# A change to a kernel

A Trainium2 kernel in raw Bass. Each change is traced through the code before it is run; then its result is given, and at the end why.

## The inputs

From the reference program:

~~~python
D_MODEL = 2048
BATCH = 1
SEQ = 256
DEPTH = 1
CHUNK = 64
EPS = 1e-6
ATTN_HEADS = 16
ATTN_KV_HEADS = 2
ATTN_HEAD_DIM = 64
ATTN_GROUP = ATTN_HEADS // ATTN_KV_HEADS
ATTN_WIDTH = ATTN_HEADS * ATTN_HEAD_DIM
ATTN_KV_WIDTH = ATTN_KV_HEADS * ATTN_HEAD_DIM
WINDOW = 128
WINDOW_CHUNKS = WINDOW // CHUNK
HG_WIDTH = D_MODEL - ATTN_WIDTH
HG_EXPAND = 128
HG_HEADS = HG_WIDTH // HG_EXPAND
HG_KEY_DIM = HG_EXPAND
HG_VAL_DIM = HG_WIDTH // HG_HEADS
HG_KEY_WIDTH = HG_HEADS * HG_KEY_DIM
D_MIX = ATTN_WIDTH + HG_WIDTH
D_FF = 5632
CONV_WIDTH = 3
SPLIT_SIZES = (ATTN_WIDTH, ATTN_KV_WIDTH, ATTN_KV_WIDTH, HG_KEY_WIDTH, HG_KEY_WIDTH, HG_WIDTH, HG_WIDTH)
SPLIT_POINTS = tuple(int(s) for s in np.cumsum(SPLIT_SIZES)[:-1])
D_IN_PROJ = int(sum(SPLIT_SIZES))
kernel_name = "hybrid_swa_hgrn2_convffn"
_drawn_inputs = setup_inputs
def setup_inputs(seed: int = 0) -> dict:
    key = jax.random.key(seed)
    ks = jax.random.split(key, 16)
    nrm = jax.random.normal
    return {
        "x": nrm(ks[0], (BATCH, SEQ, D_MODEL), jnp.float32),
        "attn_norm": 1.0 + 0.02 * nrm(ks[1], (DEPTH, D_MODEL), jnp.float32),
        "w_in": nrm(ks[2], (DEPTH, D_MODEL, D_IN_PROJ), jnp.float32) * D_MODEL ** -0.5,
        "q_norm": 1.0 + 0.02 * nrm(ks[3], (DEPTH, ATTN_HEAD_DIM), jnp.float32),
        "k_norm": 1.0 + 0.02 * nrm(ks[4], (DEPTH, ATTN_HEAD_DIM), jnp.float32),
        "attn_sinks": 0.5 * nrm(ks[5], (DEPTH, ATTN_HEADS), jnp.float32),
        "hg_lb_logits": 0.5 * nrm(ks[6], (DEPTH + 1, HG_KEY_WIDTH), jnp.float32),
        "hg_norm": 1.0 + 0.02 * nrm(ks[7], (DEPTH, HG_VAL_DIM), jnp.float32),
        "w_out": nrm(ks[8], (DEPTH, D_MIX, D_MODEL), jnp.float32) * D_MIX ** -0.5,
        "ffn_norm": 1.0 + 0.02 * nrm(ks[9], (DEPTH, D_MODEL), jnp.float32),
        "w_ffn_up": nrm(ks[10], (DEPTH, D_MODEL, 2 * D_FF), jnp.float32) * D_MODEL ** -0.5,
        "ffn_conv_w": nrm(ks[11], (DEPTH, CONV_WIDTH, 2 * D_FF), jnp.float32) * CONV_WIDTH ** -0.5,
        "ffn_conv_b": 0.01 * nrm(ks[12], (DEPTH, 2 * D_FF), jnp.float32),
        "w_ffn_down": nrm(ks[13], (DEPTH, D_FF, D_MODEL), jnp.float32) * D_FF ** -0.5,
    }
def setup_inputs(seed=0):
    import zlib
    import numpy as np
    out = dict(_drawn_inputs(seed))
    spreads = {}
    factors = {'attn_norm': 3.967,
     'q_norm': 8.0,
     'k_norm': 8.0,
     'attn_sinks': 8.0,
     'hg_norm': 6.236,
     'ffn_norm': 11.593,
     'ffn_conv_b': 24.499}
    for name, (base, spread) in spreads.items():
        noise = np.random.default_rng([zlib.crc32(name.encode()), seed]).standard_normal(out[name].shape)
        drawn = base * np.exp(spread * noise) if base else spread * noise
        out[name] = __import__('jax').numpy.asarray(drawn.astype(out[name].dtype))
    for name, factor in factors.items():
        out[name] = (out[name] * factor).astype(out[name].dtype)
    return out
~~~

## The kernel

This version passes the check below. Parts that the changes do not touch are left out, as marked.

~~~python
import concourse.bass as bass
from concourse import mybir
from contextlib import ExitStack
F32 = mybir.dt.float32
F32R = mybir.dt.float32r
I32 = mybir.dt.int32
ACT = mybir.ActivationFunctionType
ALU = mybir.AluOpType
AX = mybir.AxisListType.X
P = 128
D_MODEL, SEQ, CHUNK = 2048, 256, 64
EPS = 1e-6
HEADS, KV_HEADS, HEAD_DIM = 16, 2, 64
HG_HEADS, HG_DIM = 8, 128
D_FF, CONV = 5632, 3
KT = D_MODEL // P
KT_FF = D_FF // P
TT = SEQ // P
RING = 4
HALF_UNIT = 512
FREE = 1
BANK_PAIRS = 2
GC = 256
GT = 512
Q_GROUPS = HEADS * HEAD_DIM // GC
PAIRS = HG_HEADS // 2
COL_Q, COL_KV = 0, HEADS * HEAD_DIM
COL_HQ = COL_KV + 2 * KV_HEADS * HEAD_DIM
COL_HF = COL_HQ + HG_HEADS * HG_DIM
COL_HI = COL_HF + HG_HEADS * HG_DIM
COL_HG = COL_HI + HG_HEADS * HG_DIM
BLOCK = 4
LEVELS = [4, 8, 16, 32, 64]
MASKED_LEVELS = LEVELS[:-1]
NARROW = 32
NL = len(LEVELS)
HALF = P // 2
UP_GROUPS = D_FF // GC
OUT_GROUPS = D_MODEL // GT
COLUMN_TILES = [slice(0, HALF), slice(HALF, P)]
NARROW_TILES = [slice(k, k + NARROW) for k in range(0, P, NARROW)]
CHUNKS = KT // 4
Q_F0 = 1 + Q_GROUPS
QUADS_OUT = KT // 8
Q_OUT = Q_F0 + 4 * PAIRS
Q_UP = Q_OUT + QUADS_OUT * OUT_GROUPS
# ... lines 47 to 53 stand in the diff
EIGHT_AT = [[at for at, kind in enumerate(pattern) if kind != "S"] for pattern in PATTERNS]
RESIDENT_SUMS = 14
PARKED_SUMS = SEVENS - RESIDENT_SUMS
LAST_PARKED_TURN = 7
FIRST_PARKED_TURN = LAST_PARKED_TURN - PARKED_SUMS + 1
SEVEN_ORDER = [*range(FIRST_PARKED_TURN), *range(RESIDENT_SUMS, SEVENS), *range(FIRST_PARKED_TURN, RESIDENT_SUMS)]
LAST_SUM_IN_DRAM = [SEVEN_ORDER[turn] for turn in range(SEVENS) if turn % 3]
K_PAIR_AT = [[SEVEN_ORDER[SEVEN_AT[pair].index(at)] if at in SEVEN_AT[pair] else SEVENS + EIGHT_AT[pair].index(at)
# ... lines 62 to 68 stand in the diff
def slots_in_turn():
    slot_of, turn = [None] * OLD_RING, 0
    for kind in KINDS[OLD_RING:]:
        if kind in "CD":
            slot_of.append(SMALL_SLOT)
        else:
            slot_of.append(turn % SMALL_SLOT)
            turn += 1
    return slot_of
SLOT_OF = slots_in_turn()
HI_SLOTS = 2
SUM_STEP = (8, 3)
FIRST_SUM_UNIT, SUM_PAUSES = 20, [(30, 38), (110, 120)]
SCRATCH = 1024
G_OUT = 0
G_UP = G_OUT + OUT_GROUPS
G_DOWN = G_UP + 2 * UP_GROUPS
KEYS = 2 * P
PENALTIES = 12
FAR = -1e34
ROW = P * 4
EXP_MAX = 2.0 ** 62
FORGET_MIN = 2.0 ** -63
def hybrid_layer(nc, x, attn_norm, w_in, q_norm, k_norm, sinks, lb_logits, hg_norm, w_out,
                 ffn_norm, w_up, conv_w, conv_b, w_down, out):
    ctx = ExitStack()
    with ctx:
        def sb(name, shape, dt=F32):
            return ctx.enter_context(nc.sbuf_tensor(name, shape, dt))
        def sem(name):
            return ctx.enter_context(nc.semaphore(name))
        def align_next(name):
            start = nc.sbuf_base + -nc.sbuf_base % 32
            if start % ROW:
                sb(name, [P, (-start % ROW) // 4])
        align_next("ahead_of_tiles")
        more_start = nc.sbuf_base
        sb("more_sums", [P, 14 * 256])
        xt = sb("xt", [P, TT, D_MODEL])
        xt_region = [nc.sbuf_base - TT * D_MODEL * 4, nc.sbuf_base]
        hs = sb("hs", [P, KT, 2 * SEQ], F32R)
        hs_region = [nc.sbuf_base - KT * 2 * SEQ * 4, nc.sbuf_base]
        raw = sb("raw", [P, RING, 1024])
        w_hi = sb("w_hi", [P, RING, 1024], F32R)
        w_lo = sb("w_lo", [P, RING, 1024], F32R)
        consts_start = nc.sbuf_base
        neg_sink = sb("neg_sink", [P, HEADS])
        sink = sb("sink", [P, HEADS])
        eps = sb("eps", [P, 1])
        N_SMALL = 2 * HG_HEADS + 3 + 2 * KT
        N_CONV = 2 * D_FF // P
        cols = sb("cols", [P, N_SMALL + (1 + CONV) * N_CONV])
        lb = sb("lb", [P, HG_HEADS])
        one_lb = sb("one_lb", [P, HG_HEADS])
        lb_t = sb("lb_t", [P, 4, HG_HEADS])
        qk_gain = sb("qk_gain", [P, 1])
        q_eps = sb("q_eps", [P, TT])
        q_scale = sb("q_scale", [P, 2, TT, 2])
        ss = sb("ss", [P, TT])
        ss_part = sb("ss_part", [P, TT, OUT_GROUPS])
        x_rms_row = sb("x_rms_row", [P, SEQ])
        neg_ss = sb("neg_ss", [P, TT])
        o_ss = sb("o_ss", [P, TT * 2])
        partial_of_p7 = nc.alloc_sbuf_tensor_at("partial_of_p7", [P, GT], F32, offset=consts_start)[:, :]
        assert consts_start + GT * 4 <= nc.sbuf_base
        X_GAIN = [0, KT]
        LB = 2 * KT
        Q_GAIN = LB + 2 * HG_HEADS
        K_GAIN = Q_GAIN + 1
        HG_GAIN = Q_GAIN + 2
        C_BIAS = N_SMALL
        def conv_col(tap):
            return N_SMALL + (1 + tap) * N_CONV
        def region(name, size):
            align_next("ahead_of_" + name)
            sb(name, [P, size // 4])
            return [nc.sbuf_base - size, nc.sbuf_base]
        def sb_at(place, name, shape, dt=F32):
            size = 4
            for n in shape[1:]:
# ... lines 149 to 236 left out
        parked = nc.dram_tensor("x2_parked", (SEQ, D_MODEL), F32)
# ... lines 238 to 342 left out
        def is_seven(pair, at):
            return PATTERNS[pair][at] == "S"
# ... lines 345 to 349 left out
        def fourth_sums_loaded(q):
            n = sum(last_sum_in_dram(m) and SLOT_OF[m] == SLOT_OF[q] for m in range(OLD_RING, q + 1))
            return 16 * n
        def piece_number(q, piece):
            return Q_DOWN * RING + 2 * q + "ab".index(piece)
        def parts_of(q):
            return "xyz" if is_seven(*divmod(q, QUADRUPLES)) else "ab"
        def part_number(q, part):
            return Q_DOWN * RING + sum(len(parts_of(n)) for n in range(q)) + parts_of(q).index(part)
        def last_part_in(q, piece, same_place, blocks):
            last = []
            for n in range(*blocks(q, piece).indices(7)):
                users = [part_number(m, p) for m in range(OLD_RING, q) if same_place(m) for p in parts_of(m)
# ... lines 363 to 368 left out
        def hi_part_before(q, piece):
            return last_part_in(q, piece, lambda m: m % HI_SLOTS == q % HI_SLOTS, blocks_of)
        LAST_OLD = part_number(OLD_RING - 1, "b")
        def last_old_in(units):
            return max(n for n in range(LAST_OLD - RING + 1, LAST_OLD + 1) if n % RING in units)
# ... lines 374 to 392 left out
        def hi_slot(q, piece):
            return hi_slots[q % HI_SLOTS][:, blocks_of(q, piece), :]
# ... lines 395 to 398 left out
        def down_loads(q, piece):
            n = sum(2 if is_seven(*divmod(m, QUADRUPLES)) and piece == "a" else 1 for m in range(OLD_RING, q + 1)
# ... lines 401 to 432 left out
        def _(sp):
# ... lines 434 to 481 left out
            with sp.Fori(0, UP_GROUPS) as g:
                load_channels(g * 2 + Q_UP, w_up_v, g * GC)
                load_channels(g * 2 + Q_UP + 1, w_up_v, g * GC + D_FF)
            def fetch_sums(pair):
                if pair == 0:
                    sp.wait_ge(gated_lo, UP_GROUPS)
# ... lines 488 to 509 left out
            def wait_for_slot(q, part):
# ... lines 511 to 513 left out
                elif SLOT_OF[q] == 2:
                    wait_until_used(sp, last_old_in({"a": (0, 1), "x": (0, 1), "y": (1, 2), "z": (2,), "b": (2, 3)}[part]))
                elif SLOT_OF[q] == SMALL_SLOT and part == "b":
# ... lines 517 to 537 left out
            for q in range(OLD_RING):
                load_old(q)
            wait_until_used(sp, Q_DOWN * RING - 1)
            sp.wait_ge(sums_added, 16 * (2 * SEVENS + len(LAST_SUM_IN_DRAM)))
            for pair in range(COLUMN_PAIRS):
                for at in range(QUADRUPLES):
                    if q_of(pair, at) < OLD_RING:
# ... lines 545 to 628 left out
        def _(act):
# ... lines 630 to 634 left out
            def make_hi(quad, i):
                act.wait_ge(loaded[i], loads_until(quad) * 16)
                act.wait_ge(units_used, quad * RING + i + 1)
                act.copy(w_hi[:, i, :], raw[:, i, :]).then_inc(units_hi, 1)
# ... lines 639 to 717 left out
            def copy_halves(quad, n, banks):
# ... lines 719 to 721 left out
                elif n <= Q_GROUPS:
# ... lines 723 to 828 left out
            def f_slot_of_next(j, quad, last=False):
                act.wait_ge(units_used, (quad + 1) * RING)
                for t in range(TT):
                    done = act.activation(V[:, t, :], bank_ig[j][t][:, OF_I], ACT.Identity, scale=ss[:, t:t + 1])
                done.then_inc(v_made, 1)
                act.wait_ge(silu_q, j + 1)
                act.wait_ge(negated, 1)
                for t in range(TT):
                    done = act.activation(SG[:, t * GC:(t + 1) * GC], bank_ig[j][t][:, OF_G], ACT.Exp,
                                          scale=neg_ss[:, t:t + 1])
                done.then_inc(sg_exp, 1)
                make_hi(quad + 1, 0)
                sigmoid_rest(j * 3 + 2)
                make_hi(quad + 1, 1)
                act.wait_ge(o_made, j + 1)
                for n in range(TT * 2):
                    done = act.activation(SQ[:, n * P:(n + 1) * P], bank_o[:, n * P:(n + 1) * P], ACT.Square,
                                          accum_out=o_ss[:, n:n + 1])
                done.then_inc(o_squared, 1)
                act.wait_ge(o_squared, j + 1)
                act.activation(o_ss[:, :], o_ss[:, :], ACT.Ln, scale=1.0 / HG_DIM, bias=eps[:, :])\
                    .then_inc(o_ln, 1)
                act.wait_ge(o_ln, j + 1)
                act.activation(o_ss[:, :], o_ss[:, :], ACT.Exp, scale=-0.5).then_inc(o_rs, 1)
                make_hi(quad + 1, 2)
                if not last:
                    copy_halves(quad, Q_GROUPS + 2 * j + 2, banks_f[j + 1])
                make_hi(quad + 1, 3)
            q_slot(0, Q_F0 + 1, attention_ends=True)
            for j in range(PAIRS - 1):
                i_slot(j, j * 4 + Q_F0 + 2)
                g_slot(j, j * 4 + Q_F0 + 3)
                f_slot_of_next(j, j * 4 + Q_F0 + 4)
                q_slot(j + 1, j * 4 + Q_F0 + 5)
            i_slot(PAIRS - 1, Q_OUT - 2)
            g_slot(PAIRS - 1, Q_OUT - 1)
            f_slot_of_next(PAIRS - 1, Q_OUT, last=True)
            hg_mix_hi(PAIRS - 1)
            def second_norm(n):
                act.wait_ge(groups_evacuated, G_OUT + n + 1 + BANK_PAIRS)
                c = slice(n * GT, (n + 1) * GT)
                for t in range(TT):
                    second_hi_round(n, t, (CHUNKS + n) * TT + t, bank[4 + t])
                for t in range(TT):
                    act.activation(squares[:, t, c], xt[:, t, c], ACT.Square,
                                   accum_out=ss_part[:, t, n:n + 1]).then_inc(x_squared, 1)
                act.dma_start(parked_v[:, :, c], xt[:, :, c]).then_inc(x2_parked, 16)
            for i in range(RING):
                make_hi(Q_OUT + 2, i)
            for n in range(1, OUT_GROUPS):
                make_hi(Q_OUT + 2 * n + 1, 0)
                second_norm(n - 1)
                for i in range(1, RING):
                    make_hi(Q_OUT + 2 * n + 1, i)
                for i in range(RING):
                    make_hi(Q_OUT + 2 * n + 2, i)
            make_hi(Q_UP + 1, 0)
            second_norm(OUT_GROUPS - 1)
            make_hi(Q_UP + 1, 1)
            act.wait_ge(x_summed, 2)
            for t in range(TT):
                inverse_rms(t, TT + t)
            act.preload_act_table_set("silu_and_others")
            make_hi(Q_UP + 1, 2)
            spread_row(1)
            make_hi(Q_UP + 1, 3)
            def last_tap(n, ab, g):
                act.wait_ge(groups_evacuated, n + BANK_PAIRS + G_UP + 1)
                for c in range(2):
                    col = g * 2 + ab * (N_CONV // 2) + c
                    act.activation(C[:, ab, c, :], U[:, c, 2:SEQ + 2], ACT.Identity,
                                   scale=cols[:, bass.ds(col + conv_col(2), 1)],
                                   bias=cols[:, bass.ds(col + C_BIAS, 1)]).then_inc(tap2, 1)
            def a_work(g, quad):
                make_hi(quad, 0)
                act.wait_ge(ab_made, g + FREE)
                last_tap(g * 2, 0, g)
                make_hi(quad, 1)
                act.wait_ge(tap0, g * 4 + 2)
                a = C[:, 0, :, :].rearrange("p c t -> p (c t)")
                act.activation(a, a, ACT.Silu).then_inc(silu_a, 1)
                for i in range(2, RING):
                    make_hi(quad, i)
            def b_work(g, quad):
                make_hi(quad, 0)
                last_tap(g * 2 + 1, 1, g)
                make_hi(quad, 1)
                make_hi(quad, 2)
                act.wait_ge(ab_made, g + 1 + FREE)
                act.copy(gated[:, bass.ds(g * 2, 2), 0:SEQ], C[:, 1, :, :]).then_inc(gated_hi, 1)
                make_hi(quad, 3)
            def hi_of_sums(g):
                blocks = C[:, 1, :, :].rearrange("p c (t m) -> p (c t) m", t=TT)
                if g == 7:
                    act.wait_ge(x2_parked, 16 * OUT_GROUPS)
                if g > RESIDENT_SUMS:
                    act.wait_ge(sum_parked, 16 * (g - RESIDENT_SUMS))
                act.wait_ge(s_made, g + 1)
                act.copy(gated[:, 2 * g, P:2 * P], blocks[:, 0, :])
                act.copy(s_tiles[g][0][:, :, :], blocks[:, 1:4, :]).then_inc(s_rounded, 1)
            def park_sums(g):
                act.wait_ge(s_split, g + 1)
                act.dma_start(sums_in_dram_v[:, g - RESIDENT_SUMS, :, :], at_the_end.bitcast(F32))\
                    .then_inc(sum_parked, 16)
            for g in range(SEVENS + 1):
                a_work(g, g * 2 + Q_UP + 2)
                if g > RESIDENT_SUMS:
                    park_sums(g - 1)
                b_work(g, g * 2 + Q_UP + 3)
                if g < SEVENS:
                    hi_of_sums(g)
            with act.Fori(SEVENS + 1, UP_GROUPS - 1) as g:
                a_work(g, g * 2 + Q_UP + 2)
                b_work(g, g * 2 + Q_UP + 3)
            a_work(UP_GROUPS - 1, Q_DOWN)
            act.wait_ge(sum_parked, 16 * PARKED_SUMS)
            b_work(UP_GROUPS - 1, Q_DOWN + 1)
            def hi_of(pair, at):
                q = q_of(pair, at)
                for part in parts_of(q):
                    if part == "z":
                        act.wait_ge(sums_of_block_made, seven_of(pair, at) + 1)
                        if last_sum_in_dram(q):
                            act.wait_ge(fourth_loaded[SLOT_OF[q]], fourth_sums_loaded(q))
                    else:
                        wait_for_down(act, q, {"x": "a", "y": "b"}.get(part, part))
                    if q == OLD_RING:
                        of_raw = last_old_in({"x": (0, 1), "y": (1, 2), "z": (2, 3)}[part])
                        act.wait_ge(units_split, of_raw + 1 + RING)
                    elif q == OLD_RING + 1:
                        if part == "x":
                            act.wait_ge(units_split, last_old_in((3,)) + 1 + RING)
                        wait_until_used(act, last_old_in({"x": (0,), "y": (1,), "z": (2,)}[part]))
                    else:
                        wait_until_used(act, hi_part_before(q, part))
                    copied = act.copy(hi_slot(q, part), raw_of(q, part))
                    if part != "y":
                        copied.then_inc(units_hi, 1)
                    if (q, part) in MERGE_BEHIND:
                        copy_partial(MERGE_BEHIND.index((q, part)))
            def copy_partial(pair):
                wait_until_used(act, part_number(q_of(pair, SEVEN_AT[pair][-1]), "z"))
                act.copy(partial, bank_p1(pair)[:, :]).then_inc(partial_copied, 1)
            for pair in range(COLUMN_PAIRS):
                for at in range(QUADRUPLES):
                    if q_of(pair, at) >= OLD_RING:
                        hi_of(pair, at)
                    if pair == 1 and at == 1:
                        act.wait_ge(out_added, 4)
                        for t in range(TT):
                            act.dma_start(out_pair_v[:, t, :, 0, :],
                                          x2[:, t, :].rearrange("p (b m) -> p b m", b=2)).then_inc(stored, 16)
            for n, (b, t) in enumerate(LAST_BANKS[:-1]):
                act.wait_ge(out_added, 4 + n + 1)
                act.dma_start(out_v[:, t, out_columns(1, b)], x2[:, t, b * GT:(b + 1) * GT]).then_inc(stored, 16)
            for n, half in enumerate((FIRST_HALF, SECOND_HALF)):
                c = out_columns(1, 1)
                act.wait_ge(out_added, 8 + n)
                act.dma_start(out_v[:, 1, c.start + half.start:c.start + half.stop],
                              x2[:, 1, GT + half.start:GT + half.stop]).then_inc(stored, 16)
            act.wait_ge(stored, 16 * (TT + len(LAST_BANKS) + 1))
        @block.vector
        def _(dve):
            def make_lo(quad, i):
                dve.wait_ge(units_hi, quad * RING + i + 1)
                dve.tensor_tensor(w_lo[:, i, :], raw[:, i, :], w_hi[:, i, :].bitcast(F32), ALU.subtract)\
                    .then_inc(units_split, 1)
            def evacuate(group, n, units, dst):
                dve.wait_ge(units_used, units + RING)
                b0, b1 = pair_of(group)
                dve.tensor_reduce(dst[:, 0, :], b0[:, :].rearrange("p (h t) -> p t h", h=2), AX, ALU.add)
                dve.tensor_reduce(dst[:, 1, :], b1[:, :].rearrange("p (h t) -> p t h", h=2), AX, ALU.add)\
                    .then_inc(u_summed, 1)
                dve.wait_ge(u_summed, n + 1)
                dve.tensor_tensor(dst, dst, x_rms_row[:, :].rearrange("p (c t) -> p c t", c=1)
                                  .broadcast_to([P, 2, SEQ]), ALU.mult).then_inc(groups_evacuated, 1)
            def second_lo_round(k, t, n, out_b):
                dve.wait_ge(h_hi, n + 1)
                for i in range(4):
                    col = X_GAIN[1] + 4 * k + i
                    tokens = slice(t * P, (t + 1) * P)
                    last = dve.scalar_tensor_tensor(hs[:, 4 * k + i, SEQ + t * P:SEQ + (t + 1) * P],
                                                    out_b[:, i * P:(i + 1) * P], cols[:, col:col + 1],
                                                    hs[:, 4 * k + i, tokens].bitcast(F32),
                                                    ALU.mult, ALU.subtract)
                last.then_inc(h_lo, 1)
            def low_parts_of_x(n, tokens):
                for i in range(2):
                    tile = 2 * n + i
                    last = dve.scalar_tensor_tensor(hs[:, tile, SEQ + tokens.start:SEQ + tokens.stop],
                                                    bank_x[n][:, i * SEQ + tokens.start:i * SEQ + tokens.stop],
                                                    cols[:, X_GAIN[0] + tile:X_GAIN[0] + tile + 1],
                                                    hs[:, tile, tokens].bitcast(F32),
                                                    ALU.mult, ALU.subtract)
                return last
            def first_lo(n):
                dve.wait_ge(h_hi, n + 1)
                low_parts_of_x(n, slice(P if n == 0 else 0, SEQ)).then_inc(h_lo, 1)
            def take(quad, src, dst):
                dve.wait_ge(units_used, (quad + 2) * RING)
                dve.tensor_tensor(dst, src[:, :].rearrange("p (a t) -> p a t", a=2),
                                  x_rms_row[:, :].rearrange("p (a t) -> p a t", a=1).broadcast_to([P, 2, SEQ]),
                                  ALU.mult).then_inc(w_in_taken, 1)
            def take_halves(n, banks, dst):
                add_halves(n, banks, dst).then_inc(halves_added, 1)
                dve.wait_ge(halves_added, n - Q_GROUPS + 1)
                dve.tensor_tensor(dst, dst,
                                  x_rms_row[:, :].rearrange("p (a t) -> p a t", a=1).broadcast_to([P, 2, SEQ]),
                                  ALU.mult).then_inc(w_in_taken, 1)
            def add_halves(n, banks, dst):
                for b in range(2):
                    dve.wait_ge(halves_copied, 2 * n + b + 1)
                    last = dve.tensor_tensor(dst[:, b, :], banks[b][:, 0:SEQ], RS[:, b * SEQ:(b + 1) * SEQ], ALU.add)
# ... lines 1042 to 1310 left out
            def g_slot(j, quad):
                make_lo(quad + 1, 0)
                make_lo(quad + 1, 1)
                gather_scores(j, 0)
                make_lo(quad + 1, 2)
                gather_scores(j, 1)
                make_lo(quad + 1, 3)
            def f_slot_of_next(j, quad, last=False):
                clamp(j * 3 + 2)
                make_lo(quad + 1, 0)
                dve.wait_ge(sg_made, j * 3 + 3)
                for t in range(TT):
                    last_of = dve.scalar_tensor_tensor(GE[:, t, :], bank_ig[j][t][:, OF_G], ss[:, t:t + 1],
                                                       SG[:, t * GC:(t + 1) * GC], ALU.mult, ALU.mult)
                last_of.then_inc(silu_g, 1)
                make_lo(quad + 1, 1)
                dve.wait_ge(o_rs, j + 1)
                dve.wait_ge(silu_g, j + 1)
                for t in range(TT):
                    for h in range(2):
                        n = t * 2 + h
                        last_of = dve.scalar_tensor_tensor(OG[:, t, h, :], bank_o[:, n * P:(n + 1) * P],
                                                           o_ss[:, n:n + 1], GE[:, t, h * P:(h + 1) * P],
                                                           ALU.mult, ALU.mult)
                last_of.then_inc(o_gated, 1)
                make_lo(quad + 1, 2)
                if not last:
                    take_halves(Q_GROUPS + 2 * j + 2, banks_f[j + 1], SG[:, :].rearrange("p (a t) -> p a t", a=2))
                make_lo(quad + 1, 3)
            q_slot(0, Q_F0 + 1, attention_ends=True)
            for j in range(PAIRS - 1):
                i_slot(j, j * 4 + Q_F0 + 2)
                g_slot(j, j * 4 + Q_F0 + 3)
                f_slot_of_next(j, j * 4 + Q_F0 + 4)
                q_slot(j + 1, j * 4 + Q_F0 + 5)
            i_slot(PAIRS - 1, Q_OUT - 2)
            g_slot(PAIRS - 1, Q_OUT - 1)
            f_slot_of_next(PAIRS - 1, Q_OUT, last=True)
            hg_mix_lo(PAIRS - 1)
            def add_to_x(group, units, n):
                dve.wait_ge(units_used, units + RING)
                c = bass.ds(n * GT, GT)
                for t in range(TT):
                    last = dve.tensor_tensor(xt[:, t, c], xt[:, t, c], pair_of(group)[t][:, :], ALU.add)
                last.then_inc(groups_evacuated, 1)
            def second_norm(n):
                for t in range(TT):
                    second_lo_round(n, t, (CHUNKS + n) * TT + t, bank[4 + t])
            for i in range(RING):
                make_lo(Q_OUT + 2, i)
            for n in range(1, OUT_GROUPS):
                add_to_x(G_OUT + n - 1, (Q_OUT + n * QUADS_OUT) * RING, n - 1)
                make_lo(Q_OUT + 2 * n + 1, 0)
                second_norm(n - 1)
                for i in range(1, RING):
                    make_lo(Q_OUT + 2 * n + 1, i)
                for i in range(RING):
                    make_lo(Q_OUT + 2 * n + 2, i)
            add_to_x(G_UP - 1, Q_UP * RING, OUT_GROUPS - 1)
            dve.memset(U[:, :, 0:2], 0.0).then_inc(u_cleared, 1)
            make_lo(Q_UP + 1, 0)
            second_norm(OUT_GROUPS - 1)
            dve.wait_ge(x_squared, 2 * TT + TT * OUT_GROUPS)
            dve.tensor_reduce(ss[:, :], ss_part[:, :, :], AX, ALU.add).then_inc(x_summed, 1)
            for i in range(1, RING):
                make_lo(Q_UP + 1, i)
            dve.wait_ge(row_made, 2)
            def taps(n, ab, g, quad):
                dst = U[:, :, 2:SEQ + 2]
                evacuate(G_UP + ab, n, (n + Q_UP + 1) * RING, dst)
                make_lo(quad, 0)
                for tap, before, after in ((1, tap2, tap1), (0, tap1, tap0)):
                    for c in range(2):
                        col = g * 2 + ab * (N_CONV // 2) + c + conv_col(tap)
                        dve.wait_ge(before, n * 2 + c + 1)
                        dve.scalar_tensor_tensor(C[:, ab, c, :], U[:, c, tap:tap + SEQ],
                                                 cols[:, bass.ds(col, 1)], C[:, ab, c, :],
                                                 ALU.mult, ALU.add).then_inc(after, 1)
                make_lo(quad, 1)
            def a_work(g, quad):
                taps(g * 2, 0, g, quad)
                for i in range(2, RING):
                    make_lo(quad, i)
            def b_work(g, quad, sums_too=False):
                taps(g * 2 + 1, 1, g, quad)
                dve.wait_ge(silu_a, g + 1)
                dve.wait_ge(tap0, g * 4 + 4)
                a = C[:, 0, :, :].rearrange("p c t -> p (c t)")
                b = C[:, 1, :, :].rearrange("p c t -> p (c t)")
                dve.tensor_tensor(b, a, b, ALU.mult).then_inc(ab_made, 1)
                make_lo(quad, 2)
                dve.wait_ge(gated_hi, g + 1)
                dve.tensor_tensor(gated[:, bass.ds(g * 2, 2), SEQ:2 * SEQ], C[:, 1, :, :],
                                  gated[:, bass.ds(g * 2, 2), 0:SEQ].bitcast(F32), ALU.subtract)\
                    .then_inc(gated_lo, 1)
                if sums_too:
                    sums_of_activations(g)
                make_lo(quad, 3)
            def sums_of_activations(g):
                blocks = C[:, 1, :, :].rearrange("p c (t m) -> p (c t) m", t=TT)
                a11, a21, a12, a22 = [blocks[:, n, :] for n in range(4)]
                dve.wait_ge(gated_lo, g + 1)
                dve.tensor_tensor(a22, a21, a22, ALU.subtract).then_inc(summed_step, 1)
                dve.wait_ge(summed_step, 3 * g + 1)
                dve.tensor_tensor(a21, a11, a21, ALU.subtract).then_inc(summed_step, 1)
                dve.wait_ge(summed_step, 3 * g + 2)
                dve.tensor_tensor(a11, a22, a11, ALU.subtract).then_inc(summed_step, 1)
                dve.wait_ge(summed_step, 3 * g + 3)
                dve.tensor_tensor(a12, a11, a12, ALU.add).then_inc(s_made, 1)
            def lo_of_sums(g):
                blocks = C[:, 1, :, :].rearrange("p c (t m) -> p (c t) m", t=TT)
                dve.wait_ge(s_rounded, g + 1)
                dve.tensor_tensor(gated[:, 2 * g, SEQ + P:2 * SEQ], blocks[:, 0, :],
                                  gated[:, 2 * g, P:2 * P].bitcast(F32), ALU.subtract)
                dve.tensor_tensor(s_tiles[g][1][:, :, :], blocks[:, 1:4, :],
                                  s_tiles[g][0][:, :, :].bitcast(F32), ALU.subtract).then_inc(s_split, 1)
            for g in range(SEVENS):
                a_work(g, g * 2 + Q_UP + 2)
                b_work(g, g * 2 + Q_UP + 3, sums_too=True)
                lo_of_sums(g)
            with dve.Fori(SEVENS, UP_GROUPS - 1) as g:
                a_work(g, g * 2 + Q_UP + 2)
                b_work(g, g * 2 + Q_UP + 3)
            a_work(UP_GROUPS - 1, Q_DOWN)
            b_work(UP_GROUPS - 1, Q_DOWN + 1)
            c0, c1 = slice(0, GT), slice(GT, 2 * GT)
            def free_the_banks(pair):
                wait_until_used(dve, part_number(q_of(pair, SEVEN_AT[pair][-1]), "z"))
                dve.wait_ge(x2_back, 16 * 4 * (pair + 1))
                dve.tensor_tensor(x2[:, 0, c0], x2[:, 0, c0], bank_q5(pair)[:, :], ALU.add)
                dve.tensor_tensor(x2[:, 1, c0], x2[:, 1, c0], bank_q5(pair)[:, :], ALU.add).then_inc(banks_merged, 1)
                dve.wait_ge(partial_copied, pair + 1)
                dve.tensor_tensor(x2[:, 0, c1], x2[:, 0, c1], bank_p1(pair)[:, :], ALU.add).then_inc(banks_merged, 1)
                dve.tensor_tensor(partial, partial, bank_p6(pair)[:, :], ALU.add).then_inc(banks_merged, 1)
                dve.wait_ge(banks_merged, 4 * pair + 3)
                dve.tensor_tensor(partial_of_p7, partial, bank_p7(pair)[:, :], ALU.add).then_inc(banks_merged, 1)
            def rest_of_merge(pair):
                dve.wait_ge(banks_merged, 4 * pair + 4)
                dve.tensor_tensor(x2[:, 0, c0], x2[:, 0, c0], partial, ALU.subtract)
                dve.tensor_tensor(x2[:, 1, c1], x2[:, 1, c1], partial_of_p7, ALU.add)
                dve.tensor_tensor(x2[:, 1, c0], x2[:, 1, c0], partial_of_p7, ALU.subtract).then_inc(merged, 1)
            def split(q, piece):
                dve.wait_ge(units_hi, piece_number(q, piece) + 1)
                dve.tensor_tensor(lo_slot(q, piece), raw_of(q, piece), hi_slot(q, piece).bitcast(F32),
                                  ALU.subtract).then_inc(units_split, 1)
            def sums_of_weights(pair, at):
                q = q_of(pair, at)
                raw_blocks = slots[SLOT_OF[q]][0]
                b22, b12, sum_2, sum_3, sum_4 = [raw_blocks[:, m, :] for m in (1, 2, 4, SUM_3_AT, SUM_4_AT)]
                wait_for_down(dve, q, "a")
                wait_for_down(dve, q, "b")
                before = raw_part_before(q, "z")
                if before is not None:
                    wait_until_used(dve, before)
                elif SLOT_OF[q] == 2:
                    wait_until_used(dve, last_old_in((2, 3)))
                if not last_sum_in_dram(q):
                    dve.tensor_tensor(sum_4, sum_2, b22, ALU.add)
                dve.tensor_tensor(sum_3, sum_2, b12, ALU.subtract).then_inc(sums_of_block_made, 1)
            def lo_of(pair, at):
                q = q_of(pair, at)
                if is_seven(pair, at):
                    sums_of_weights(pair, at)
                    dve.wait_ge(sums_of_block_made, seven_of(pair, at) + 1)
                for piece in "ab":
                    split(q, piece)
                    if (q, piece) == ADDED_BEHIND:
                        add_last(0)
                    if (q, piece) in MERGE_BEHIND:
                        free_the_banks(MERGE_BEHIND.index((q, piece)))
            def add_last(pair):
                dve.wait_ge(merged, pair + 1)
                for n, (b, t) in enumerate(LAST_BANKS):
                    c = slice(b * GT, (b + 1) * GT)
                    if n < len(LAST_BANKS) - 1 or pair == 1:
                        dve.wait_ge(bank_done, pair * (len(LAST_BANKS) - 1) + n + 1)
                    else:
                        wait_until_used(dve, part_number(q_of(pair, QUADRUPLES - 1), "b"))
                    dve.tensor_tensor(x2[:, t, c], x2[:, t, c], bank_c(pair, t, b)[:, :], ALU.add)\
                        .then_inc(out_added, 1)
            for pair in range(COLUMN_PAIRS):
                for at in range(QUADRUPLES):
                    if q_of(pair, at) >= OLD_RING:
                        lo_of(pair, at)
                    for merging in range(COLUMN_PAIRS):
                        if q_of(pair, at) == MERGE_BEHIND[merging][0]:
                            rest_of_merge(merging)
            add_last(1)
            wait_until_used(dve, part_number(q_of(1, QUADRUPLES - 1), "b"))
            dve.wait_ge(out_added, 8)
            second = slice(GT + GT // 2, 2 * GT)
            dve.tensor_tensor(x2[:, 1, second], x2[:, 1, second], last_half(1), ALU.add).then_inc(out_added, 1)
        @block.tensor
        def _(pe):
            def transpose(dst, src, n=P):
                return pe.transpose(dst, src, ident[0:n, 0:n])
            def keep_busy(times, c=slice(0, P)):
                for _ in range(times):
                    pe.matmul(bank[7][:, c], all_mean[:, :], all_mean[:, :], start=True, stop=True)
            def turn_x(n, t):
                for i in range(2):
                    last = transpose(bank_x[n][:, i * SEQ + t * P:i * SEQ + (t + 1) * P],
                                     xt[:, t, (2 * n + i) * P:(2 * n + i + 1) * P])
                if t == TT - 1:
                    last.then_inc(x_transposed, 1)
                elif n == 0:
                    last.then_inc(front_turned, 1)
            def second_norm(n):
# ... lines 1519 to 1864 left out
            with pe.Fori(1, UP_GROUPS) as g:
# ... lines 1866 to 1874 left out
            def hi_and_lo(q, piece, m):
                if q < OLD_RING:
# ... lines 1877 to 1879 left out
            def of_slot(q, m):
                return hi_slots[q % HI_SLOTS][:, m, :], slots[SLOT_OF[q]][1][:, m, :]
# ... lines 1882 to 1933 left out
            for pair in range(COLUMN_PAIRS):
                for at in range(QUADRUPLES):
# ... lines 1936 to 1938 left out
                    if pair == 0 and at == QUADRUPLES - 1:
                        pe.wait_ge(gated_lo, UP_GROUPS)
# ... lines 1941 to 1944 left out
                    elif is_seven(pair, at):
# ... lines 1946 to 1969 left out
~~~

## The check

Each version is built for the chip and then run in the instruction-level simulator with its race detector on. The run must end, and the outputs must be finite and agree with the reference within bounds. A version can fail by a data race, a semaphore race, a deadlock, NaN or inf, wrong values, a read of memory that it has not written, or a refusal by the build. The simulator fills memory that was never written with NaN and refuses most reads of bytes that still belong to an earlier tile. The race detector takes semaphore waits and drains, with what follows from them, as order. Queue order serves between TensorE's matmuls and transposes, except in the row-tile case below; on another engine it does not order a compute instruction's write after an earlier compute instruction's read, whatever the distance. It also counts as data races, when nothing orders them, two engines on one PSUM bank and 32-partition quadrant, reads included; two matmuls from different row tiles of one tiling mode into one bank and quadrant; and two Pool instructions in which different Q7 cores both read or both write the same 16 partitions, the cores being counted from each operand's start partition. A wait on an engine's compute instruction covers its earlier compute instructions. Most reads of SBUF or PSUM bytes last written under another tensor's name are refused, padding included.

## Change 1, to the kernel above

~~~diff
--- before.py
+++ after.py
@@ -47,7 +47,7 @@
 Q_DOWN = Q_UP + 2 * UP_GROUPS
 QUADRUPLES = KT_FF // 2
 COLUMN_PAIRS = OUT_GROUPS // 2
-PATTERNS = ["CCCCSSSSSSSSSSSSSSSSSc", "CcSSSSSSSDSSSSSSSSSSCc"]
+PATTERNS = ["CCCSSSSSSSSDSSSSSSSSSc", "CcSSSSSSSDSSSSSSSSSSCc"]
 KINDS = "".join(PATTERNS)
 SEVENS = PATTERNS[0].count("S")
 SEVEN_AT = [[at for at, kind in enumerate(pattern) if kind == "S"] for pattern in PATTERNS]
@@ -62,7 +62,7 @@
               for at in range(QUADRUPLES)] for pair in range(COLUMN_PAIRS)]
 ADDED_BEHIND = (23, "a")
 MERGE_BEHIND = [(22, "a"), (43, "b")]
-OLD_RING = 4
+OLD_RING = 3
 SLOTS = 4
 SUM_3_AT, SUM_4_AT = 6, 5
 SMALL_SLOT = SLOTS - 1
~~~

### Trace

1. The hunks.
   - Hunk 1 changes `PATTERNS[0]` from `CCCC` + 17 `S` + `c` to `CCC` + 8 `S` + `D` + 9 `S` + `c`. It touches `KINDS`, `SEVEN_AT`, `EIGHT_AT`, `K_PAIR_AT`, `SLOT_OF` and the part numbers.
   - Hunk 2 sets `OLD_RING` from 4 to 3. It touches `SLOT_OF`, `LAST_OLD`, `last_old_in`, and the first users of `slots` and `hi_slots`.

2. Counts. The new pattern has 3+8+1+9+1 = 22 entries, equal to `QUADRUPLES`. It holds 17 `S`, as does pattern 1, so `SEVENS` stays 17. `PARKED_SUMS` = 3 and `FIRST_PARKED_TURN` = 5. `EIGHT_AT[0]` becomes [0,1,2,11,21], five entries as in `EIGHT_AT[1]` = [0,1,9,20,21]. Each K pair is therefore still covered once per column pair, and the last one remains at 21, where `pe.wait_ge(gated_lo, UP_GROUPS)` stands. No arithmetic error here.

3. Raw slots. `KINDS[3:]` gives q3..q10 the turns 0..7, slots 0,1,2,0,1,2,0,1. q11 (`D`) gets `SMALL_SLOT` = 3. q12..q20 take turns 8..16, and q21 takes turn 17, slot 2. From q12 on the slots match the old ones. q11 is now the first user of slot 3, where q22 was before. Its waits and its place lie partly in omitted lines, so nothing is claimed of them.

4. Does the old-ring arithmetic survive an odd `OLD_RING`? Let B = `Q_DOWN * RING`, a multiple of 4. `LAST_OLD` was B+7 and is now B+5. `range(LAST_OLD - RING + 1, LAST_OLD + 1)` is B+2..B+5. Unit 0 is last used by B+4, unit 1 by B+5, unit 2 by B+2 and unit 3 by B+3. That matches q1 in units 2,3 and q2 in units 0,1, so the helper adapts.

5. Is the hi ring treated the same way? The write goes to `hi_slots[q % HI_SLOTS]`, with `HI_SLOTS = 2`. Formerly q4, the `q == OLD_RING` case, wrote `hi_slots[0]`, and q5, the `OLD_RING + 1` case, wrote `hi_slots[1]`. Now q3 writes `hi_slots[1]` and q4 writes `hi_slots[0]`. The parity is swapped, while the two branches of `hi_of` still go by `OLD_RING`.

6. What do the branches protect? The first waits only on `units_split`, for units (0,1), (1,2), (2,3), under the name `of_raw`: it protects the raw ring, whose reader is the DVE split. The second waits on `units_split` for unit (3,), then `wait_until_used` for units 0, 1 and 2, as suits memory read by TensorE. Seven blocks of 512 fp32 are 14 KiB, or 3.5 units of 4 KiB. Two slots laid from the start of `raw` would be raw 0..3.5 and raw 3.5 through `w_hi` unit 2, which fits both branches exactly. The definition of `hi_slots` is left out, so this layout is inferred from those waits.

7. First trip, q3. Part x waits for `units_split` of B+5 (plus the `1 + RING` offset), then copies into `hi_slots[1]`: the end of raw unit 3 and `w_hi` unit 0. TensorE reads `w_hi` unit 0 for B+4, q2 piece a. Part y waits the same and reaches `w_hi` unit 1, which TensorE reads for B+5. The split of B+5 is what lets TensorE begin that unit; it does not show that the matmuls are done. Nothing printed on ACT waits for B+5 to be used.

8. Could the load order it? `wait_for_down(act, 3, "a")` covers the DMA into raw slot 0. The printed `wait_until_used(sp, Q_DOWN * RING - 1)` reaches only units before B, and the printed old-unit waits concern slot 2. The slot 0 condition is partly omitted, but the old ring's B+5 is not shown in it. This gives no visible closing order.

9. q4 now writes `hi_slots[0]`, the raw ring. It waits for units 0, 1 and 2 used and unit 3 split; a used unit was split first. That direction appears safe. From q5 on, `hi_part_before` goes by `m % HI_SLOTS` and adapts.

10. Merging. `SEVEN_AT[0][-1]` is still 20 and `MERGE_BEHIND` still names q22 and q43, so the bank-freeing waits keep their places.

11. Weighing: the strongest fault is the parity swap at q3, where an ACT copy over `w_hi` is unordered with TensorE's reads of q2's high parts. The race detector would flag it whatever the timing. Wrong values would be secondary. The remaining doubt is the unseen layout of `hi_slots`. The forecast is a data race.

Verdict before the run: it fails with a data race (chance of passing: 17 in 100).

### Result

The version deadlocked.

~~~text
DeadlockException: Deadlock detected!
simulate(): machine quiescent with 43 timeline(s) still parked — deadlock:
  core 0 I-2864: parked on SemWait { wait: SyncWait { sync_type: semaphore, id: 102, ant_name: Some("loaded2"), wait_mode: sem_ge_imm, wait_value: Some(1328), wait_reg: None }, receive_overhead_ns: 4 }
  core 0 I-5471: parked on SemWait { wait: SyncWait { sync_type: semaphore, id: 104, ant_name: Some("units_hi"), wait_mode: sem_ge_imm, wait_value: Some(299), wait_reg: None }, receive_overhead_ns: 7 }
  core 0 I-623: parked on SemWait { wait: SyncWait { sync_type: semaphore, id: 208, ant_name: Some("gated_lo"), wait_mode: sem_ge_imm, wait_value: Some(22), wait_reg: None }, receive_overhead_ns: 0 }
  core 0 I-8783: parked on SemWait { wait: SyncWait { sync_type: semaphore, id: 105, ant_name: Some("units_split"), wait_mode: sem_ge_imm, wait_value: Some(303), wait_reg: None }, receive_overhead_ns: 29 }
[cut]
~~~

## Trying a fix

`Q_DOWN` is 73. The last `b_work(UP_GROUPS - 1, Q_DOWN + 1)` still converts four units of quad 74, numbers 296 to 299, but `OLD_RING = 3` makes `LAST_OLD` 297. ACT in `make_hi(74, 2)` likely owns `loaded2` >= 1328 (83 * 16), a load that never comes. DVE in `make_lo(74, 2)` waits for `units_hi` >= 74*4+3 = 299, ahead of its 22nd `gated_lo`, for which a `gated_lo` waiter is parked. `units_split` >= 303 is likely TensorE at q3: 298 + 1 + `RING`. The final calls must stop at `LAST_OLD`, on both engines, while loop calls keep four. The same stale dependence on an even `OLD_RING` stands in `hi_of`, step 5 of the trace: its two first-use branches must follow `q % HI_SLOTS`.

~~~diff
--- before.py
+++ after.py
@@ -910,12 +910,14 @@
                 for i in range(2, RING):
                     make_hi(quad, i)
-            def b_work(g, quad):
+            def b_work(g, quad, units=RING):
                 make_hi(quad, 0)
                 last_tap(g * 2 + 1, 1, g)
                 make_hi(quad, 1)
-                make_hi(quad, 2)
+                if units > 2:
+                    make_hi(quad, 2)
                 act.wait_ge(ab_made, g + 1 + FREE)
                 act.copy(gated[:, bass.ds(g * 2, 2), 0:SEQ], C[:, 1, :, :]).then_inc(gated_hi, 1)
-                make_hi(quad, 3)
+                if units > 3:
+                    make_hi(quad, 3)
             def hi_of_sums(g):
                 blocks = C[:, 1, :, :].rearrange("p c (t m) -> p (c t) m", t=TT)
@@ -943,5 +945,5 @@
             a_work(UP_GROUPS - 1, Q_DOWN)
             act.wait_ge(sum_parked, 16 * PARKED_SUMS)
-            b_work(UP_GROUPS - 1, Q_DOWN + 1)
+            b_work(UP_GROUPS - 1, Q_DOWN + 1, units=LAST_OLD + 1 - (Q_DOWN + 1) * RING)
             def hi_of(pair, at):
                 q = q_of(pair, at)
@@ -953,8 +955,8 @@
                     else:
                         wait_for_down(act, q, {"x": "a", "y": "b"}.get(part, part))
-                    if q == OLD_RING:
+                    if q < OLD_RING + HI_SLOTS and q % HI_SLOTS == 0:
                         of_raw = last_old_in({"x": (0, 1), "y": (1, 2), "z": (2, 3)}[part])
                         act.wait_ge(units_split, of_raw + 1 + RING)
-                    elif q == OLD_RING + 1:
+                    elif q < OLD_RING + HI_SLOTS:
                         if part == "x":
                             act.wait_ge(units_split, last_old_in((3,)) + 1 + RING)
@@ -1392,5 +1394,5 @@
                 for i in range(2, RING):
                     make_lo(quad, i)
-            def b_work(g, quad, sums_too=False):
+            def b_work(g, quad, sums_too=False, units=RING):
                 taps(g * 2 + 1, 1, g, quad)
                 dve.wait_ge(silu_a, g + 1)
@@ -1399,5 +1401,6 @@
                 b = C[:, 1, :, :].rearrange("p c t -> p (c t)")
                 dve.tensor_tensor(b, a, b, ALU.mult).then_inc(ab_made, 1)
-                make_lo(quad, 2)
+                if units > 2:
+                    make_lo(quad, 2)
                 dve.wait_ge(gated_hi, g + 1)
                 dve.tensor_tensor(gated[:, bass.ds(g * 2, 2), SEQ:2 * SEQ], C[:, 1, :, :],
@@ -1406,5 +1409,6 @@
                 if sums_too:
                     sums_of_activations(g)
-                make_lo(quad, 3)
+                if units > 3:
+                    make_lo(quad, 3)
             def sums_of_activations(g):
                 blocks = C[:, 1, :, :].rearrange("p c (t m) -> p (c t) m", t=TT)
@@ -1433,5 +1437,5 @@
                 b_work(g, g * 2 + Q_UP + 3)
             a_work(UP_GROUPS - 1, Q_DOWN)
-            b_work(UP_GROUPS - 1, Q_DOWN + 1)
+            b_work(UP_GROUPS - 1, Q_DOWN + 1, units=LAST_OLD + 1 - (Q_DOWN + 1) * RING)
             c0, c1 = slice(0, GT), slice(GT, 2 * GT)
             def free_the_banks(pair):
~~~

With `units` at 2, ACT and DVE both end at 298 conversions, and q3's first piece supplies number 299, so `gated_lo` reaches 22 and the counts join. q3 now waits as the second hi slot needs and q4 as the first does; neither wait turns back on itself. What remains open is unprinted: the place and first-use waits of slot 3, now entered by q11 instead of q22, and the TensorE handling of a `D` in column pair 0. Chance of passing: 62 in 100.

The patched version passed the check.

The run confirms that the deadlock is gone and that no race or wrong value shows; the patched version was not run on a chip. The `b_work` hunks cure the fault. The `hi_of` hunks rest on the inferred `hi_slots` layout, and no run tested them alone. Nothing of the change is given up. The guards cover units 2 and 3 only, so `OLD_RING = 2` would need them on units 0 and 1 too.

## Why change 1 failed

The rule comes from the code: each wait needs increments that can still come, and the two units past `LAST_OLD` have none, since `for q in range(OLD_RING): load_old(q)` no longer loads them. The bodies of `load_old` and `loads_until` are left out, so the link to the parked `loaded2` wait is inferred from the count and from the patch. With four old quadruples, 2·4 = 8 units filled quads 73 and 74 exactly, which protected the last `b_work`. A chip would hang too: the Trainium skill's page "Debugging Trainium Hangs" names unsatisfiable semaphore waits as a cause.

The trace in hindsight. Step 4 is true of the helper: `last_old_in` does range over B+2 to B+5 and adapts. Its omission was the miss, since it took the helper for the whole old-ring arithmetic and did not ask who produces the old units. Step 1 had already left `load_old`'s range and the last `b_work` out of what `OLD_RING` touches. `b_work(UP_GROUPS - 1, Q_DOWN + 1)` was never visited. Its `make_hi(quad, 2)` and `make_hi(quad, 3)`, against `piece_number(3, "a")` = 298, the same number as quad 74's unit 2, would have shown two makers for one unit and no old load for the first.

Steps 5 to 8 named a possible second fault, the parity swap at q3, which rests on the inferred layout. No run shows it, since the deadlock comes first and the patched version already selects the branch by `q % HI_SLOTS`, so that q3 there waits for units 0, 1 and 2 to be used. Step 11 ranked that race first, although a wait that never ends stops ACT before its copies for q3 are reached.

To carry over. When a ring's length constant changes, count the units that each engine still produces in fixed-size quads at the boundary and compare them with the loads issued; here six loaded units met eight expected ones.
